# A change to a kernel

A Trainium2 kernel in raw Bass. Each change is traced through the code before it is run; then its result is given, and at the end why.

## The inputs

From the reference program:

~~~python
D_MODEL = 2048
BATCH = 1
SEQ = 256
DEPTH = 1
DEC_BATCH = 8
DEC_SEQ = 1
PAST_LEN = 256
PAGE_SIZE = 128
N_META = 16
SB_HEADS = 16
SB_HEAD_DIM = 64
D_ATTN = SB_HEADS * SB_HEAD_DIM
SB_SCALE = SB_HEAD_DIM ** -0.5
SB_BIAS_INIT = -7.0
Q_BLOCK = 128
D_CONV = D_MODEL // 2
CONV_WIDTH = 31
PEER_HEADS = 8
PEER_N_KEYS = 128
PEER_N_EXPERTS = PEER_N_KEYS * PEER_N_KEYS
PEER_QUERY_DIM = 256
PEER_HALF = PEER_QUERY_DIM // 2
PEER_TOPK = 16
PEER_TOKEN_CHUNK = 128
IN_COLS = 3 * D_ATTN + 2 * D_CONV + 2 * D_MODEL
SPLITS = (D_ATTN, 2 * D_ATTN, 3 * D_ATTN, 3 * D_ATTN + 2 * D_CONV, 3 * D_ATTN + 2 * D_CONV + D_MODEL)
RMS_EPS = 1e-6
LN_EPS = 1e-5
kernel_name = "hybrid_stickbreak_conformer_peer_step"
_drawn_inputs = setup_inputs
def setup_inputs(seed: int = 0) -> dict:
    key = jax.random.key(seed)
    ks = jax.random.split(key, 24)
    n_pages = PAST_LEN // PAGE_SIZE
    n_used = DEC_BATCH * n_pages
    n_pool = n_used + (n_used + 3) // 4
    f32 = jnp.float32
    def nrm(k, shape, scale):
        return jax.random.normal(k, shape, f32) * scale
    page_table = jax.random.permutation(ks[0], n_pool)[:n_used].reshape(DEC_BATCH, n_pages).astype(jnp.int32)
    return {
        'x_prompt': nrm(ks[1], (BATCH, SEQ, D_MODEL), 1.0),
        'x_sample': nrm(ks[2], (DEC_BATCH, DEC_SEQ, D_MODEL), 1.0),
        'cache_k': nrm(ks[3], (DEPTH, n_pool, PAGE_SIZE, SB_HEADS, SB_HEAD_DIM), 1.0),
        'cache_v': nrm(ks[4], (DEPTH, n_pool, PAGE_SIZE, SB_HEADS, SB_HEAD_DIM), 1.0),
        'state_conv': nrm(ks[5], (DEPTH, DEC_BATCH, CONV_WIDTH - 1, D_CONV), 0.5),
        'page_table': page_table,
        'meta_tokens': nrm(ks[6], (N_META, D_MODEL), 1.0),
        'norm_mix_g': 1.0 + nrm(ks[7], (DEPTH, D_MODEL), 0.02),
        'w_in': nrm(ks[8], (DEPTH, D_MODEL, IN_COLS), D_MODEL ** -0.5),
        'sb_bias': SB_BIAS_INIT + nrm(ks[22], (DEPTH, SB_HEADS), 0.1),
        'w_dw': nrm(ks[9], (DEPTH, CONV_WIDTH, D_CONV), CONV_WIDTH ** -0.5),
        'b_dw': nrm(ks[10], (DEPTH, D_CONV), 0.02),
        'conv_ln_g': 1.0 + nrm(ks[11], (DEPTH, D_CONV), 0.02),
        'conv_ln_b': nrm(ks[12], (DEPTH, D_CONV), 0.02),
        'w_branch_attn': nrm(ks[13], (DEPTH, D_ATTN, D_MODEL), D_ATTN ** -0.5),
        'w_branch_conv': nrm(ks[14], (DEPTH, D_CONV, D_MODEL), D_CONV ** -0.5),
        'w_out': nrm(ks[15], (DEPTH, D_MODEL, D_MODEL), D_MODEL ** -0.5),
        'norm_ffn_g': 1.0 + nrm(ks[16], (DEPTH, D_MODEL), 0.02),
        'w_query': nrm(ks[17], (DEPTH, D_MODEL, PEER_HEADS * PEER_QUERY_DIM), D_MODEL ** -0.5),
        'sub_keys': nrm(ks[18], (DEPTH, 2, PEER_N_KEYS, PEER_HALF), PEER_HALF ** -0.5),
        'expert_u': nrm(ks[19], (DEPTH, PEER_N_EXPERTS, D_MODEL), D_MODEL ** -0.5),
        'expert_v': nrm(ks[20], (DEPTH, PEER_N_EXPERTS, D_MODEL), 0.5 * PEER_HEADS ** -0.5),
        'norm_final_g': 1.0 + nrm(ks[21], (D_MODEL,), 0.02),
    }
def setup_inputs(seed=0):
    import zlib
    import numpy as np
    out = dict(_drawn_inputs(seed))
    spreads = {}
    factors = {'cache_k': 3.058,
     'cache_v': 2.873,
     'sb_bias': 8.0,
     'b_dw': 3.749,
     'conv_ln_g': 4.952,
     'conv_ln_b': 5.439,
     'w_branch_attn': 2.854,
     'norm_ffn_g': 4.301,
     'norm_final_g': 2.759}
    for name, (base, spread) in spreads.items():
        noise = np.random.default_rng([zlib.crc32(name.encode()), seed]).standard_normal(out[name].shape)
        drawn = base * np.exp(spread * noise) if base else spread * noise
        out[name] = __import__('jax').numpy.asarray(drawn.astype(out[name].dtype))
    for name, factor in factors.items():
        out[name] = (out[name] * factor).astype(out[name].dtype)
    return out
~~~

## The kernel

This version passes the check below. Parts that the changes do not touch are left out, as marked.

~~~python
from contextlib import ExitStack
import concourse.bass as bass
from concourse import mybir
F32 = mybir.dt.float32
F32R = mybir.dt.float32r
U32 = mybir.dt.uint32
I32 = mybir.dt.int32
ACT = mybir.ActivationFunctionType
ALU = mybir.AluOpType
AX_X = mybir.AxisListType.X
P = 128
D = 2048
KD = D // P
SEQ, DEC, META = 256, 8, 16
LIVE = SEQ + DEC
NT = LIVE + META
HEADS, HD = 16, 64
DA = HEADS * HD
KA = DA // P
DC = 1024
KC = DC // P
TAPS = 31
PAGES = 2
PH, PK = 8, 16
NK = 128
RMS_EPS, LN_EPS = 1e-6, 1e-5
HALF = 8
QT = HALF // 2
RAW, SPLIT = 4, 4
AHEAD = 3
T_IN, T_BR, T_OUT, T_QRY = 72, 16, 16, 16
PAIR_ATT = 24
PAIR_Q, PAIR_V, PAIR_GLU, PAIR_IN = 4, 12, 20, T_IN // 2
PAIR_BR = PAIR_IN + T_BR // 2
PAIR_OUT = PAIR_BR + T_OUT // 2
PAIR_QRY = PAIR_OUT + T_QRY // 2
PAIR_U = PAIR_QRY + NK // 2
HEAD_SPLITS = 28
DEC_PAIRS = 3
SPARE_TILE = 80
GT = 4
TG = 32
TD = LIVE - TG
PARTS = P // TG
TT = 3
NEG_BIG = -3.0e38
MASKED = -1.0e30
def spread(ap, at, count):
    wide = ap.unsqueeze(at)
    shape = list(wide.shape)
    shape[at] = count
    return wide.broadcast_to(shape)
def trunk(nc, *args):
    with ExitStack() as ctx:
        program(nc, ctx, *args)
def program(nc, ctx, weights, xT, gains, u_tiles, expert_v, v_rows, cache_k, cache_v, stateT, page_table, sb_bias,
          w_dwT, conv_vecs, sub_keysT, yT, kvT, conv_p, conv_s):
    at = {}
    base = 16512
    def place(name, offset, shape, dt=F32):
        size = 4
        for n in shape[1:]:
            size *= n
        t = nc.alloc_sbuf_tensor_at(name, shape, dt, offset=base + offset)
# ... lines 65 to 73 stand in the diff
    bias = place("bias", at["gain"], [P, HEADS])
    eps = place("eps", at["bias"], [P, 2])
    pages = place("pages", at["eps"], [P, DEC * PAGES], I32)
    page_f = place("page_f", at["pages"], [P, DEC * PAGES])
    part = place("part", at["page_f"], [P, 2])
    rows = place("rows", at["part"], [P, DEC * PAGES], I32)
    neg_tri = place("neg_tri", at["rows"], [P, P])
    neg_ones = place("neg_ones", at["neg_tri"], [P, P])
    mask = place("mask", at["neg_ones"], [P, P])
    pen = place("pen", at["mask"], [P, P])
    dw = place("dw", at["pen"], [P, KC, TAPS])
    cvec = place("cvec", at["dw"], [P, 3, KC])
    early = at["cvec"]
    ust = [place(f"ust{b}", at["rows"] + 1056 * b, [P, LIVE]) for b in range(2)]
    sums = place("sums", at["ust1"], [P, 2, TT, PH])
    gch = place("gch", at["sums"], [P, 3, TG])
    gw = place("gw", at["gch"], [P, TG])
    gu = place("gu", at["gw"], [P, TG])
    same = place("same", at["gu"], [P, TG])
    poff = place("poff", at["same"], [P, 2])
    assert at["poff"] <= early
    X = 38400
    assert early <= X
    gates = place("gates", X, [P, 2 * KD, LIVE])
    h2 = [place("h2_hi", X, [P, KD, LIVE], F32R), place("h2_lo", X + 16896, [P, KD, LIVE], F32R)]
    Y = X + 33792
    x = place("x", Y, [P, KD, NT])
    yc = place("yc", at["x"], [P, KC, LIVE])
    attn = place("attn", at["yc"], [P, KA, LIVE])
    qkv = place("qkv", at["attn"], [P, 3 * KA, NT])
    work = place("work", at["qkv"], [P, 4, NT])
    rstd = place("rstd", at["work"], [P, NT])
    root = place("root", at["rstd"], [P, NT])
    tmp = place("tmp", at["root"], [P, NT])
    Z = at["tmp"]
    h = [place("h_hi", Z, [P, KD, NT], F32R), place("h_lo", Z + 17920, [P, KD, NT], F32R)]
    PADC = TAPS - 1
    cv = place("cv", at["h_lo"], [P, KC, PADC + META + SEQ])
    st = place("st", at["cv"], [P, KC * DEC * PADC + PADC])
    sg = place("sg", at["st"], [P, NT])
    stp = place("stp", at["sg"], [P, DEC, PADC])
    stn = place("stn", at["stp"], [P, KC, DEC])
    sqs = place("sqs", Z + 17920, [P, KD, NT])
    qb = [place("qb0", X, [P, DA]), place("qb1", X + 11 * 1056, [P, DA])]
    prod = place("prod", at["qb0"], [P, DA])
    q8 = place("q8", at["qb0"], [DEC, DA])
    zd = place("zd", X + 8 * 1056, [P, DEC, PAGES, HEADS])
    ed = place("ed", at["zd"], [P, DEC, PAGES, HEADS])
    sd = place("sd", at["ed"], [P, DEC, PAGES, HEADS])
    assert at["sd"] <= X + 11 * 1056 and at["qb1"] <= X + 16 * 1056
    ring = place("ring", X + 16 * 1056, [P, 4, DA])
    assert at["ring"] <= Y
    GH = 4
    ZW, ZM = GH * 384, 256
    z = place("z", Y, [P, ZW + ZM])
    e = place("e", at["z"], [P, ZW + ZM])
    vn = place("vn", at["e"], [P, 2, 2, P])
    vb = place("vb", at["vn"], [GH * META, 2, P])
    assert at["vb"] <= at["x"]
    sp_ = place("sp_", at["stn"], [P, ZW + ZM])
    kvbd = place("kvbd", at["sp_"], [P, 2 * KA, GH * META])
    selb = place("selb", at["kvbd"], [P, 7 * META])
    tri16 = place("tri16", at["selb"], [GH * META, GH * META])
    m16 = place("m16", at["tri16"], [GH * META, GH])
    bm4 = place("bm4", at["m16"], [GH * META, HEADS // GH, GH])
    bm = place("bm", at["bm4"], [GH * META, HEADS // GH])
    heads8 = place("heads8", at["bm"], [P, 2, 2, 2])
    sel = place("sel", at["heads8"], [P, 2, 2])
    mk16 = place("mk16", at["sel"], [P, HEADS])
    assert at["mk16"] <= 212800
    epad = place("epad", at["stn"], [P, DEC * PAGES, 32])
    vm = [place("vm0", at["epad"], [P, DA]), place("vm1", at["z"], [P, DA])]
    assert at["vm0"] <= at["sp_"] and at["vm1"] <= at["e"]
    QK = at["attn"]
    at_p = [place("at_hi", QK, [P, KA, LIVE], F32R), place("at_lo", QK + 8448, [P, KA, LIVE], F32R)]
    cv_p = [place("cv_hi", QK + 16896, [P, KC, LIVE], F32R), place("cv_lo", QK + 25344, [P, KC, LIVE], F32R)]
    mx = [place("mx_hi", QK + 33792, [P, KD, LIVE], F32R), place("mx_lo", QK + 50688, [P, KD, LIVE], F32R)]
    t2 = place("t2", at["mx_lo"], [P, 2, LIVE])
    W2 = Y + 110592
    work2 = place("work2", W2, [P, 4, LIVE])
    acc2 = place("acc2", at["work2"], [P, LIVE])
    rstd2 = place("rstd2", at["acc2"], [P, LIVE])
    root2 = place("root2", at["rstd2"], [P, LIVE])
    tmp2 = place("tmp2", at["root2"], [P, LIVE])
    raw2 = [place("raw2_hi", QK, [P, KD, LIVE], F32R), place("raw2_lo", QK + 16896, [P, KD, LIVE], F32R)]
    W = place("W", Y, [P, NK, TD])
    cT = place("cT", at["W"], [P, 2, TD])
    wT = place("wT", at["cT"], [P, 2, TD], F32R)
    lhot = place("lhot", at["wT"], [P, 2, GT, NK], F32R)
    rhot = place("rhot", at["lhot"], [P, 2, GT, 2, NK], F32R)
    urg = place("urg", at["W"], [P, 2, 4, TD])
    gacc = place("gacc", at["urg"], [P, 2, HALF * P])
    gsel = place("gsel", Y, [P, 2, 2, PH * PK])
    scratch = place("scratch", Y, [P, NK * LIVE])
    assert at["gacc"] <= at["scratch"] and at["rhot"] <= at["scratch"]
    Wf = scratch[:]
    spare = SPARE_TILE * LIVE
    offs = [spare]
    def carve(n):
        a = offs[0]
        offs[0] += n
        return Wf[:, a:a + n]
    sc_all = carve(TT * 2 * PH * NK).rearrange("p (t q n) -> p t q n", t=TT, q=2 * PH)
    RT = 2
    sh = carve(RT * 2 * NK).rearrange("p (t q n) -> p t q n", t=RT, q=2)
    shd = carve(2 * NK).rearrange("p (t q n) -> p t q n", t=1, q=2)
    cand = carve(RT * PK * PK).rearrange("p (t a b) -> p t a b", t=RT, a=PK)
    eq = carve(RT * PK * PK).rearrange("p (t a b) -> p t a b", t=RT, a=PK)
    top1 = carve(RT * 2 * PK).rearrange("p (t q k) -> p t q k", t=RT, q=2)
    idx1 = carve(RT * 2 * PK).rearrange("p (t q k) -> p t q k", t=RT, q=2)
    idx1f = carve(RT * 2 * PK).rearrange("p (t q k) -> p t q k", t=RT, q=2)
    top2 = carve(RT * PK).rearrange("p (t k) -> p t k", t=RT)
    pos2 = carve(RT * PK).rearrange("p (t k) -> p t k", t=RT)
    pab = carve(2 * RT * PK).rearrange("p (q t k) -> p q t k", q=2, t=RT)
    pabf = carve(2 * RT * PK).rearrange("p (q t k) -> p q t k", q=2, t=RT)
    mod8 = carve(P)
    assert offs[0] <= NK * LIVE
    qry = Wf[:, 26 * LIVE:28 * LIVE].rearrange("p (q n) -> p q n", q=2)
    skT = Wf[:, 28 * LIVE:28 * LIVE + 2 * NK].rearrange("p (q n) -> p q n", q=2)
    chosen = place("chosen", at["scratch"], [P, 3, TT, PH, PK])
    gidx = place("gidx", at["chosen"], [P, 3, TG], I32)
    assert at["gidx"] <= 212800
    x2 = place("x2", X, [P, KD, LIVE])
    whl = [place(f"whl{s}", at["scratch"] + 1856 * s, [P, 2, TD], F32R) for s in range(2)]
    dist = place("dist", at["scratch"], [P, GT, NK])
    assert at["whl1"] <= at["chosen"] and at["dist"] <= at["scratch"] + 8 * TT * PH * PK
    fin = place("fin", at["x2"], [P, 4, LIVE])
    fin_r = place("fin_r", at["fin"], [P, 4, LIVE])
    half_sum = place("half_sum", at["x2"], [P, HALF, LIVE])
    assert at["half_sum"] <= at["fin_r"]
    gat = [place(f"gat{b}", at["fin_r"] + 4096 * b, [P, HALF * P]) for b in range(2)]
    assert at["gat1"] <= Y
    ps = ctx.enter_context(nc.psum_tensor("ps", [P, 8, 512], F32))
    u_dram = nc.dram_tensor("u_spill", [NK, P, LIVE], F32, kind="Internal").ap()
    u_rows = u_dram.rearrange("n p (t o) -> (n p t) o", o=1)
    g_dram = nc.dram_tensor("g_spill", [TG, 3, PH * PK], F32, kind="Internal").ap()
    q_dram = nc.dram_tensor("q_spill", [DEC, DA], F32, kind="Internal").ap()
    x2_dram = nc.dram_tensor("x2_spill", [P, KD, LIVE], F32, kind="Internal").ap()
    def sem(name):
        return ctx.enter_context(nc.semaphore(name))
    raw_in = [sem(f"raw_in{s}") for s in range(RAW)]
    hi_done, lo_done, mm_done = sem("hi_done"), sem("lo_done"), sem("mm_done")
    tile_free = [sem("tile_free0"), sem("tile_free1")]
    vec_step = sem("vec_step")
    act_step = sem("act_step")
    steps = {"vec": 0, "act": 0}
    def vchain(ins):
        steps["vec"] += 1
        ins.then_inc(vec_step, 1)
    def vwait(dve):
        dve.wait_ge(vec_step, steps["vec"])
    a_halves = weights
    def load_half(sp, c, s, src):
# ... lines 227 to 243 stand in the diff
        pe.wait_ge(hi_done, q0 + k + 2 * RAW + 1)
        for j in range(QT):
            a = hi[k % SPLIT][:, j]
            pe.matmul(out, a, rhs[0][:, first + j, 0:n], start=start and j == 0, stop=False)
            pe.matmul(out, a, rhs[1][:, first + j, 0:n], start=False, stop=False)
        pe.wait_ge(lo_done, q0 + k + 2 * RAW + 1)
        for j in range(QT):
            m = pe.matmul(out, lo[k % SPLIT][:, j], rhs[0][:, first + j, 0:n], start=False,
                          stop=stop and j == QT - 1)
        m.then_inc(mm_done, 1)
    def pe_tile(pe, i, b, rhs, n, bank=None):
        for r in range(4):
            quarter_products(pe, 8 * i, 4 * b + r, ps[:, b if bank is None else bank, 0:n], rhs, QT * r, n,
                             r == 0, r == 3)
    def pe_pairs(pe, first, last, rhs, n):
        with pe.Fori(first, last) as i:
            for b in range(2):
                pe.wait_ge(tile_free[b], i + 1)
                pe_tile(pe, i, b, rhs, n)
    def four(split, eng, i, b):
        for k in range(4 * b + AHEAD, 4 * b + AHEAD + 4):
            split(eng, 8 * i, k)
    def act_pairs(act, first, last, even, odd):
        with act.Fori(first, last) as i:
            for b, read in ((0, even), (1, odd)):
                four(split_hi, act, i, b)
                if read:
                    tile_done(act, i, b)
                    read(i)
    sq_ready, sq_used, sum_ready, root_ready = sem("sq_ready"), sem("sq_used"), sem("sum_ready"), sem("root_ready")
    norm_ready, norm_hi, norm_lo = sem("norm_ready"), sem("norm_hi"), sem("norm_lo")
    CALL = (None, 0, KC, KC + KD)
    CALL_N = KD
    def pool_sum(pool, total, slots, j, call, n):
        pool.wait_ge(sq_ready, call + j + 1)
        if j >= 2:
            pool.wait_ge(sq_used, call + j)
        nc.gpsimd.tensor_tensor(total[:, 0:n], slots[:, 0, 0:n] if j == 1 else total[:, 0:n], slots[:, j % 4, 0:n],
                                ALU.add).then_inc(sq_used, 2 if j == 1 else 1)
    def pe_sum(pe, total, call, tiles, n):
        pe.wait_ge(sq_used, call + tiles)
        pe.matmul(ps[:, 7, 0:n], ones[:], total[:, 0:n], start=True, stop=True).then_inc(sum_ready, 1)
    def act_root(act, rt, nth, dim, e, n, at_bank=7):
        act.wait_ge(sum_ready, nth)
        nc.scalar.activation(rt[:, 0:n], ps[:, at_bank, 0:n], ACT.Sqrt, bias=eps[:, e:e + 1],
                             scale=1.0 / dim).then_inc(root_ready, 1)
    def dve_rstd(dve, n, rt, rs, tp, nth, dim, e, at_bank=7):
        dve.wait_ge(root_ready, nth)
        vchain(nc.vector.reciprocal(rs[:, 0:n], rt[:, 0:n]))
        vwait(dve)
        vchain(nc.vector.tensor_scalar(rt[:, 0:n], ps[:, at_bank, 0:n], 1.0 / dim, eps[:, e:e + 1], ALU.mult, ALU.add))
        vchain(nc.vector.tensor_tensor(tp[:, 0:n], rs[:, 0:n], rs[:, 0:n], ALU.mult))
        vwait(dve)
        vchain(nc.vector.tensor_tensor(tp[:, 0:n], tp[:, 0:n], rt[:, 0:n], ALU.mult))
        vwait(dve)
        vchain(nc.vector.tensor_scalar(tp[:, 0:n], tp[:, 0:n], -0.5, 1.5, ALU.mult, ALU.add))
        vwait(dve)
        vchain(nc.vector.tensor_tensor(rs[:, 0:n], rs[:, 0:n], tp[:, 0:n], ALU.mult))
        vwait(dve)
    def norm_scaled(src, slots, s, j, g, rs, n):
        nc.vector.scalar_tensor_tensor(out=slots[:, s, 0:n], in0=src[:, j, 0:n],
                                       scalar=gain[:, g, j:j + 1] if isinstance(j, int) else gain[:, g, bass.ds(j, 1)],
                                       in1=rs[:, 0:n], op0=ALU.mult, op1=ALU.mult).then_inc(norm_ready, 1)
    def norm_hi_part(act, parts, slots, s, j, count, n):
        act.wait_ge(norm_ready, count + 1)
        nc.scalar.copy(parts[0][:, j, 0:n], slots[:, s, 0:n]).then_inc(norm_hi, 1)
    def norm_lo_part(dve, parts, slots, s, j, count, n):
        dve.wait_ge(norm_hi, count + 1)
        nc.vector.tensor_tensor(parts[1][:, j, 0:n], slots[:, s, 0:n], parts[0][:, j, 0:n].bitcast(F32),
                                ALU.subtract).then_inc(norm_lo, 1)
    def pe_tile_follow(pe, i, b, rhs, n, ready, count):
        for r in range(4):
            pe.wait_ge(ready, count + QT * (r + 1))
            quarter_products(pe, 8 * i, 4 * b + r, ps[:, b, 0:n], rhs, QT * r, n, r == 0, r == 3)
    x_in = [sem(f"x_in{c}") for c in range(4)]
    gain_in, vec_in, const_ready = sem("gain_in"), sem("vec_in"), sem("const_ready")
    raw_h_hi, raw_h_lo = sem("raw_h_hi"), sem("raw_h_lo")
    fill0, glu_done = sem("fill0"), sem("glu_done")
    x_sq, x_sum, st_free, st_new = sem("x_sq"), sem("x_sum"), sem("st_free"), sem("st_new")
    rows_ready, part_ready, out_done, kv_done = sem("rows_ready"), sem("part_ready"), sem("out_done"), sem("kv_done")
# ... lines 324 to 362 left out
    with nc.Block() as block:
        @block.sync
        def _(sp):
            sp.dma_start(gain[:], gains).then_inc(gain_in, 16)
            for c in range(4):
                sp.dma_start(x[:, QT * c:QT * c + QT], xT[:, QT * c:QT * c + QT]).then_inc(x_in[c], 16)
                sp.dma_start(raw[:, c].rearrange("p a b -> p (a b)"), a_halves[c]).then_inc(raw_in[c], 16)
# ... lines 370 to 372 left out
            def stream(first, last):
                with sp.Fori(first, last) as i:
                    for s in range(RAW):
# ... lines 376 to 389 left out
        def _(pool):
# ... lines 391 to 395 left out
            nc.gpsimd.memset(ident[:], 0.0).then_inc(const_ready, 1)
# ... lines 397 to 403 left out
            nc.gpsimd.affine_select(out=ident[:], in_=ident[:], compare_op=ALU.not_equal, fill=1.0, base=0,
# ... lines 405 to 474 left out
        def _(act):
            act.sem_inc(hi_done, 2 * RAW)
# ... lines 477 to 481 left out
            for c in range(4):
                act.wait_ge(x_in[c], 16)
                for j in range(QT * c, QT * c + QT):
# ... lines 485 to 489 left out
            def copy_out(b):
                def f(i):
                    nc.scalar.copy(qkv[:, 2 * i + b, :], ps[:, b, 0:NT]).then_inc(tile_free[b], 1)
# ... lines 493 to 496 left out
            def gate_out(i, b):
                nc.scalar.copy(gates[:, 2 * (i - PAIR_GLU) + b, :], ps[:, b, 0:LIVE]).then_inc(tile_free[b], 1)
# ... lines 499 to 569 left out
            for g in range(NG):
# ... lines 571 to 595 left out
                if g == NG - 1:
# ... lines 597 to 601 left out
                    nc.scalar.copy(at_p[0][:, 0:KA // 2], attn[:, 0:KA // 2]).then_inc(at_hi, 1)
# ... lines 603 to 605 left out
        def _(pe):
            pe.sem_inc(o_done, 1)
            pe.sem_inc(mm_done, SPLIT)
# ... lines 609 to 615 left out
            for j in range(QT):
                m = pe.matmul(ps[:, 7, 0:NT], ones[:], sqs[:, j, :], start=j == 0, stop=j == QT - 1)
# ... lines 618 to 626 left out
            for j in range(KA):
                m = pe.transpose(ps[0:DEC, 2 + j // 4, P * (j % 4):P * (j % 4) + P], qkv[:, j, SEQ:LIVE], ident[:])
# ... lines 629 to 637 left out
            def values(g):
                pe.wait_ge(o_done, g + 1)
                for blk in range(2):
                    for j in range(2):
                        m = pe.transpose(ps[:, 5, P * (2 * blk + j):P * (2 * blk + j) + P], qkv[:, 2 * KA + 2 * g + j, P * blk:P * blk + P],
                                         ident[:])
                m.then_inc(vt_ready, 1)
                for j in range(2):
                    pe.transpose(ps[0:GH * META, 7, ZM + P * j:ZM + P * j + P], kvbd[:, KA + 2 * g + j, :],
                                 ident[:])
# ... lines 648 to 742 left out
        def _(dve):
            dve.sem_inc(lo_done, 2 * RAW)
            dve.sem_inc(glu_done, 1)
            dve.wait_ge(gain_in, 16)
            for c in range(4):
                dve.wait_ge(x_in[c], 16)
                for j in range(QT * c, QT * c + QT):
                    dve.wait_ge(raw_h_hi, j + 1)
                    nc.vector.scalar_tensor_tensor(out=h2[1][:, j, :], in0=x[:, j, 0:LIVE], scalar=gain[:, 0, j:j + 1],
                                                   in1=h2[0][:, j, :].bitcast(F32), op0=ALU.mult,
                                                   op1=ALU.subtract).then_inc(raw_h_lo, 1)
# ... lines 754 to 761 left out
            def add_squares(into, more, squares, sums):
# ... lines 763 to 765 left out
                nc.vector.tensor_tensor(sqs[:, into:into + QT, :], sqs[:, into:into + QT, :],
                                        sqs[:, more:more + QT, :], ALU.add).then_inc(x_sum, 1)
            four(split_lo, dve, 0, 0)
            add_squares(0, QT, 2 * QT, 0)
            for t in range(1, 2 * PAIR_Q):
                for k in range(4):
                    step = 4 * (t - 2) + k
                    split_lo(dve, 8 * (t // 2), 4 * (t % 2) + AHEAD + k)
                    if t == 1 and k == 1:
                        add_squares(2 * QT, 3 * QT, KD, 0)
                    if t == 1 and k == 2:
                        add_squares(0, 2 * QT, KD, 2)
# ... lines 778 to 803 left out
            nc.vector.tensor_reduce(heads8[:].rearrange("p w g c -> p (w g c)"),
                                    ident[:].rearrange("p (b h) -> p b h", h=HEADS), AX_X, ALU.add)\
                .then_inc(pick_done, 1)
            nc.vector.tensor_reduce(mk16[:], ident[:].rearrange("p (b h) -> p h b", h=HEADS), AX_X, ALU.add)\
# ... lines 808 to 943 left out
            for t in range(GATE_TILES):
# ... lines 945 to 988 left out
                if t == GATE_TILES - 3:
                    dve.wait_ge(at_hi, 1)
                    nc.vector.tensor_tensor(at_p[1][:, 0:KA // 2], attn[:, 0:KA // 2],
                                            at_p[0][:, 0:KA // 2].bitcast(F32), ALU.subtract).then_inc(at_lo, 1)
# ... lines 993 to 1002 left out
    with nc.Block() as block:
        @block.sync
        def _(sp):
            sp.dma_start(x[:], xT).then_inc(x_back, 16)
            def stream(first, last):
                with sp.Fori(first, last) as i:
                    for s in range(RAW):
# ... lines 1010 to 1017 left out
            for s in range(RAW):
# ... lines 1019 to 1041 left out
        def _(act):
            js = slice(KA // 2, KA)
            nc.scalar.copy(at_p[0][:, js], attn[:, js]).then_inc(at_hi, 1)
# ... lines 1045 to 1048 left out
            for m in range(32):
# ... lines 1050 to 1067 left out
                if m in (23, 25):
                    js = slice(KC // 2 * ((m - 23) // 2), KC // 2 * ((m - 23) // 2 + 1))
                    act.wait_ge(silu_done, KC)
                    nc.scalar.copy(cv_p[0][:, js], yc[:, js]).then_inc(cv_hi, 1)
            with act.Fori(PAIR_CV, PAIR_BR) as i:
                for b in range(2):
# ... lines 1074 to 1076 left out
                    nc.scalar.copy(mx[0][:, bass.ds(2 * n, 2), :], gates[:, bass.ds(2 * n, 2), :]).then_inc(mx_hi, 1)
# ... lines 1078 to 1102 left out
        def _(pe):
            def branch_tile(i, b, rhs):
                for r in range(4):
                    quarter_products(pe, 8 * i, 4 * b + r, ps[:, 2 * b + r // 2, 0:LIVE], rhs,
                                     QT * (r % 2), LIVE, r % 2 == 0, r % 2 == 1)
            for n in range(8):
                i, b = PAIR_IN + n // 2, n % 2
                pe.wait_ge(tile_free[b], i + 1)
                if n == 0:
                    for r in range(4):
                        pe.wait_ge(at_lo, min(r + 1, 2))
                        quarter_products(pe, 8 * i, r, ps[:, r // 2, 0:LIVE], at_p, QT * (r % 2), LIVE,
# ... lines 1115 to 1143 left out
            def query_tile(i, b):
                pe.wait_ge(tile_free[b], i + 1)
                for r in range(4):
                    if r == 2:
                        scores(i if b else i - 1, 1 - b)
                    quarter_products(pe, 8 * i, 4 * b + r, ps[:, b, 0:LIVE], raw2, QT * r, LIVE, r == 0, r == 3)
# ... lines 1150 to 1155 left out
        def _(dve):
            js = slice(KA // 2, KA)
            dve.wait_ge(at_hi, 2)
            nc.vector.tensor_tensor(at_p[1][:, js], attn[:, js], at_p[0][:, js].bitcast(F32),
                                    ALU.subtract).then_inc(at_lo, 1)
            for m in range(32):
# ... lines 1162 to 1175 left out
                if m in (24, 26):
                    js = slice(KC // 2 * ((m - 24) // 2), KC // 2 * ((m - 24) // 2 + 1))
                    dve.wait_ge(cv_hi, (m - 24) // 2 + 1)
                    nc.vector.tensor_tensor(cv_p[1][:, js], yc[:, js], cv_p[0][:, js].bitcast(F32),
                                            ALU.subtract).then_inc(cv_lo, 1)
# ... lines 1181 to 1189 left out
            with dve.Fori(PAIR_CV, PAIR_BR) as i:
                for b in range(2):
# ... lines 1192 to 1201 left out
                    nc.vector.tensor_tensor(mx[1][:, bass.ds(2 * n, 2), :], gates[:, bass.ds(2 * n, 2), :],
                                            mx[0][:, bass.ds(2 * n, 2), :].bitcast(F32), ALU.subtract)\
                        .then_inc(mx_lo, 2)
            dve.wait_ge(x_back, 16)
            with dve.Fori(PAIR_BR, PAIR_OUT) as i:
                for b in range(2):
# ... lines 1208 to 1216 left out
                    nc.vector.scalar_tensor_tensor(out=raw2[1][:, t, :], in0=x[:, t, 0:LIVE],
                                                   scalar=gain[:, 1, bass.ds(t, 1)],
                                                   in1=raw2[0][:, t, :].bitcast(F32), op0=ALU.mult,
                                                   op1=ALU.subtract).then_inc(raw2_lo, 1)
# ... lines 1221 to 1269 left out
    PAIR_H = PAIR_QRY + DEC_PAIRS
# ... lines 1271 to 1320 left out
    with nc.Block() as block:
        @block.sync
        def _(sp):
            def u_tiles_in(first, last):
                with sp.Fori(first, last) as i:
                    for s in range(RAW):
# ... lines 1327 to 1346 left out
            for s in range(RAW):
# ... lines 1348 to 1352 left out
            def stream(first, last):
                with sp.Fori(first, last) as i:
                    for s in range(RAW):
# ... lines 1356 to 1366 left out
            with sp.Fori(1, NK // 8 - 1) as i:
                for h in range(2):
                    for s in range(RAW):
# ... lines 1370 to 1374 left out
            with sp.Fori(0, NK // 4) as i:
                for s in range(RAW):
# ... lines 1377 to 1382 left out
        def _(pool):
# ... lines 1384 to 1399 left out
            pool.wait_ge(mm_done, 2 * C0 + SPLIT)
# ... lines 1401 to 1406 left out
        def _(act):
# ... lines 1408 to 1422 left out
            def w_part(c, p, i, k):
                if p == 0 and not (isinstance(i, int) and i == NK // 8 - 1 and k == 8):
                    act.wait_ge(w_mul, 2 * i + k // 4 + 1)
                act.wait_ge(mm_done, 2 * C0 + 2 * c + 2)
                nc.scalar.copy(whl[k % 2][:, 0], W[:, chunk(i, k), :]).then_inc(whi_done, 1)
# ... lines 1428 to 1463 left out
            def after_pass(p):
                if p == 0:
                    for n, m in enumerate((1, 0, 3, 2)):
                        act.wait_ge(mm_done, 2 * C0 + 2 * NK + SPLIT - 1 + n // 2)
                        if n % 2:
                            act.wait_ge(acc_hi, m + 1)
                        nc.scalar.copy(half_sum[:, 2 * m:2 * m + 2, :],
# ... lines 1471 to 1483 left out
            for m in range(4):
                act.wait_ge(acc_done, 4 + m + 1)
                nc.scalar.square(half_sum[:, 2 * m:2 * m + 2, :], x2[:, HALF + 2 * m:HALF + 2 * m + 2, :]).then_inc(fin_sq, 1)
            act_root(act, fin_r[:, 0], 4, D, 0, LIVE, bank(0))
            act.wait_ge(fin_sq, HALF + 4)
            for j in range(HALF, KD):
                scaled(j)
        @block.vector
        def _(dve):
# ... lines 1493 to 1496 left out
            def lo_next(q0, n=1):
                for _ in range(n):
                    split_lo(dve, q0, AHEAD + seen["split"])
                    seen["split"] += 1
            def top16(rows, tiles, scores, out, q0, base):
# ... lines 1502 to 1504 left out
                def best8(dst, idx, src):
                    lo_next(q0)
                    step(nc.vector.max(dst, src))
                    lo_next(q0)
# ... lines 1509 to 1519 left out
                lo_next(q0)
# ... lines 1521 to 1526 left out
                for t in range(tiles):
                    part_, v, ix = cand[rows, t].rearrange("p a b -> p (a b)"), top2[rows, t], pos2[rows, t]
                    lo_next(q0)
# ... lines 1530 to 1534 left out
                    lo_next(q0)
# ... lines 1536 to 1538 left out
                lo_next(q0)
# ... lines 1540 to 1548 left out
                for q in range(2):
                    lo_next(q0)
# ... lines 1551 to 1553 left out
                    lo_next(q0)
                    after()
                    step(nc.vector.tensor_tensor(m, m, spread(idx1f[rows, ts, q, :], 2, PK), ALU.mult))
                    lo_next(q0)
# ... lines 1558 to 1560 left out
            q0 = 8 * PAIR_QRY
            lo_next(q0)
            dve.wait_ge(shd_in, 16 * PH)
            dve.wait_ge(rows_zero, 1)
            top16(slice(0, DROWS), 1, shd, lambda q: chosen[0:DROWS, q, 2:3, 0:1, :], q0, 0)
            assert seen["split"] <= 8 * DEC_PAIRS
            lo_next(q0, 8 * DEC_PAIRS - seen["split"])
            DEC_STEPS = seen["steps"]
            seen["steps"] = 0
            for hd in range(PH):
                if hd % 2 == 0:
                    q0 = 8 * PAIR_H + HEAD_SPLITS * hd
# ... lines 1573 to 1577 left out
                top16(slice(0, P), RT, sh, lambda q: chosen[:, q, 0:RT, hd:hd + 1, :], q0, base)
                lo_next(q0, HEAD_SPLITS * (hd % 2 + 1) - seen["split"])
            sc = chosen[:, 2]
            def soft_first():
                nc.vector.tensor_copy(sums[:, 0], sc[:, :, :, 0]).then_inc(soft, 1)
                dve.wait_ge(soft, 1)
                nc.vector.tensor_tensor(sc, sc, spread(sums[:, 0], 3, PK), ALU.subtract).then_inc(soft, 1)
# ... lines 1585 to 1591 left out
            def transposed():
# ... lines 1593 to 1597 left out
                nc.vector.tensor_tensor(wT[:, 1], ps[:, 4, 0:TD], wT[:, 0].bitcast(F32), ALU.subtract).then_inc(ch_done, 1)
                dve.wait_ge(ch_done, 4)
            def sel_from_choices():
                nc.vector.tensor_scalar(poff[:, 0:1], part[:, 0:1], float(TD - 104), None, ALU.add).then_inc(sel_made, 1)
                nc.vector.tensor_tensor(mod8.rearrange("p (h t) -> p h t", t=DEC),
                                        ident[:].rearrange("p (h t) -> p h t", t=DEC),
# ... lines 1604 to 1619 left out
                nc.vector.tensor_reduce(same[:], ident[:].rearrange("p (r t) -> p t r", t=TG), AX_X, ALU.add)
# ... lines 1621 to 1645 left out
            def w_part(c, p, i, k):
                dve.wait_ge(whi_done, c + 1)
                dve.wait_ge(mm_done, 2 * C0 + 2 * c + 2)
                nc.vector.tensor_tensor(whl[k % 2][:, 1], W[:, chunk(i, k), :], whl[k % 2][:, 0].bitcast(F32),
                                        ALU.subtract).then_inc(wlo_done, 1)
# ... lines 1651 to 1656 left out
            def between(p, i, k):
# ... lines 1658 to 1685 left out
                elif isinstance(i, int) and i == LATE + 1 and k == 3:
                    dve.wait_ge(fin_sq, HALF)
                    nc.vector.tensor_reduce(ust[0][:], half_sum[:].rearrange("p j t -> p t j"), AX_X, ALU.add)\
                        .then_inc(half_total, 1)
            def after_pass(p):
                if p == 0:
                    dve.wait_ge(x2_in, 16 * KD)
                def hi_part(m):
                    a = HALF * p + 2 * m
                    nc.vector.tensor_tensor(x2[:, a:a + 2, 0:TD], x2[:, a:a + 2, 0:TD], ps[:, bank(2 * m):bank(2 * m) + 2, 0:TD],
                                            ALU.add).then_inc(acc_hi, 1)
                def lo_part(m):
                    a = HALF * p + 2 * m
# ... lines 1699 to 1701 left out
                for m in (0, 2):
                    dve.wait_ge(mm_done, 2 * C0 + 2 * NK * (p + 1) + SPLIT - 1 + m // 2)
# ... lines 1704 to 1745 left out
            for q in range(4):
                dve.wait_ge(fin_gain, HALF if q < 2 else KD if q == 3 else KD - 4)
# ... lines 1748 to 1750 left out
        def _(pe):
# ... lines 1752 to 1755 left out
            for t, n in ((0, P), (1, TD - P)):
                for q in range(3):
                    m = pe.transpose(ps[:, 2 + q, P * t:P * t + n],
                                     chosen[0:n, q, t].rearrange("p h k -> p (h k)"), ident[0:n, 0:n])
# ... lines 1760 to 1769 left out
            with pe.Fori(0, GP) as p:
                i = p + PAIR_G
                for c in range(2):
                    pe.wait_ge(tile_free[c], i + 1)
                    for r in range(4):
                        quarter_products(pe, 8 * i, 4 * c + r, ps[:, c, 0:LIVE], h2, QT * r, LIVE, r == 0, r == 3)
# ... lines 1776 to 1778 left out
            def f(c, k, start, stop, again=False):
                pe.wait_ge(wlo_done, c + 1)
                for r in range(2):
                    pe.wait_ge(hi_done, 2 * C0 + 2 * c + r + 2 * RAW + 1)
                    a, b = hi[(2 * k + r) % SPLIT], lo[(2 * k + r) % SPLIT]
                    for j in range(QT):
                        if again and j % 2 == 0:
                            pe.wait_ge(acc_hi, (QT * r + j) // 2 + 1)
# ... lines 1787 to 1789 left out
                        pe.matmul(ps[:, bank(QT * r + j), 0:2 * TD], a[:, j], whl[k % 2][:].rearrange("p a n -> p (a n)"),
                                  start=start, stop=False, skip_group_check=True)
                    pe.wait_ge(lo_done, 2 * C0 + 2 * c + r + 2 * RAW + 1)
                    for j in range(QT):
                        m = pe.matmul(ps[:, bank(QT * r + j), 0:TD], b[:, j], whl[k % 2][:, 0], start=False, stop=stop,
                                      skip_group_check=True)
                    m.then_inc(mm_done, 1)
            pe.wait_ge(g_used, GROUPS + 2)
            for p in range(2):
# ... lines 1799 to 1803 left out
                for k in range(4):
                    if k == 3:
                        pe.wait_ge(gat_used, TG * (p + 1) + 1)
                        for j in range(HALF):
# ... lines 1808 to 1813 left out
            for j in range(HALF):
                pe.wait_ge(fin_sq, HALF + j // 2 + 1)
                m = pe.matmul(ps[:, bank(0), 0:LIVE], ones[:], half_sum[:, j, :], start=False, stop=j == HALF - 1)
# ... lines 1817 to 1830 left out
def kernel(**inputs):
# ... lines 1832 to 1834 left out
    def tiles(w):
        k, c = w.shape
        return w.reshape(k // (HALF * P), HALF, P, c // P, P).transpose(3, 0, 2, 1, 4)
# ... lines 1838 to 1850 left out
    u = a["expert_u"][0].reshape(NK, NK, 2, HALF, P).transpose(1, 2, 4, 3, 0)
    arrays = {
        "weights": weights.reshape(-1, P, HALF * P),
        "xT": columns(tokens).transpose(0, 2, 1),
        "gains": columns(np.stack([a["norm_mix_g"][0], a["norm_ffn_g"][0], a["norm_final_g"]])),
        "u_tiles": u.reshape(-1, P, HALF * P),
# ... lines 1857 to 1877 left out
~~~

## The check

Each version is built for the chip and then run in the instruction-level simulator with its race detector on. The run must end, and the outputs must be finite and agree with the reference within bounds. A version can fail by a data race, a semaphore race, a deadlock, NaN or inf, wrong values, a read of memory that it has not written, or a refusal by the build. The simulator fills memory that was never written with NaN and refuses most reads of bytes that still belong to an earlier tile.

## Change 1, to the kernel above

~~~diff
--- before.py
+++ after.py
@@ -65,9 +65,11 @@
         at[name] = -(-(offset + size) // 32) * 32
         return t
     raw = place("raw", 0, [P, RAW, HALF, P])
-    hi = [place(f"hi{s}", at["raw"] + 2048 * s, [P, QT, P], F32R) for s in range(SPLIT)]
-    lo = [place(f"lo{s}", at["hi3"] + 2048 * s, [P, QT, P], F32R) for s in range(SPLIT)]
-    ident = place("ident", at["lo3"], [P, P])
+    hi_half = [place(f"hi_half{s}", at["raw"] + 4096 * s, [P, HALF, P], F32R) for s in range(2)]
+    lo_half = [place(f"lo_half{s}", at["hi_half1"] + 4096 * s, [P, HALF, P], F32R) for s in range(2)]
+    hi = [hi_half[s // 2][:, QT * (s % 2):QT * (s % 2) + QT] for s in range(SPLIT)]
+    lo = [lo_half[s // 2][:, QT * (s % 2):QT * (s % 2) + QT] for s in range(SPLIT)]
+    ident = place("ident", at["lo_half1"], [P, P])
     ones = place("ones", at["ident"], [P, P])
     iota = place("iota", at["ones"], [P, P])
     gain = place("gain", at["iota"], [P, 3, KD])
@@ -227,17 +229,17 @@
         sp.wait_ge(hi_done, 2 * c + 2)
         sp.wait_ge(lo_done, 2 * c + 2)
         sp.dma_start(raw[:, s].rearrange("p a b -> p (a b)"), src).then_inc(raw_in[s], 16)
-    def raw_quarter(k):
-        return raw[:, k // 2 % RAW, QT * (k % 2):QT * (k % 2) + QT]
     def split_hi(act, q0, k):
-        act.wait_ge(raw_in[k // 2 % RAW], 2 * q0 + 16 * (k // (2 * RAW)) + 16)
-        act.wait_ge(mm_done, q0 + k + 1)
-        nc.scalar.copy(hi[k % SPLIT][:], raw_quarter(k)).then_inc(hi_done, 1)
+        if k % 2:
+            act.wait_ge(raw_in[k // 2 % RAW], 2 * q0 + 16 * (k // (2 * RAW)) + 16)
+            act.wait_ge(mm_done, q0 + k + 1)
+            nc.scalar.copy(hi_half[k // 2 % 2][:], raw[:, k // 2 % RAW]).then_inc(hi_done, 2)
     def split_lo(dve, q0, k):
-        dve.wait_ge(hi_done, q0 + k + 2 * RAW + 1)
-        dve.wait_ge(mm_done, q0 + k + 1)
-        nc.vector.tensor_tensor(lo[k % SPLIT][:], raw_quarter(k), hi[k % SPLIT][:].bitcast(F32),
-                                ALU.subtract).then_inc(lo_done, 1)
+        if k % 2:
+            dve.wait_ge(hi_done, q0 + k + 2 * RAW + 1)
+            dve.wait_ge(mm_done, q0 + k + 1)
+            nc.vector.tensor_tensor(lo_half[k // 2 % 2][:], raw[:, k // 2 % RAW], hi_half[k // 2 % 2][:].bitcast(F32),
+                                    ALU.subtract).then_inc(lo_done, 2)
     def tile_done(eng, i, b):
         eng.wait_ge(mm_done, 8 * i + 4 * b + 4 + SPLIT)
     def quarter_products(pe, q0, k, out, rhs, first, n, start, stop):
~~~

### Trace

1. The diff, hunk by hunk.
- Hunk 1: the four `hi{s}` and four `lo{s}` tensors of 2048 bytes per partition become `hi_half0/1` and `lo_half0/1`, shape `[P, HALF, P]` F32R, 4096 bytes each. `hi[s]` and `lo[s]` become slices of them. `ident` is placed after `lo_half1`.
- Hunk 2: `raw_quarter` is removed. `split_hi` and `split_lo` emit nothing for even `k`. For odd `k` they process a whole `raw` slot into `hi_half[k // 2 % 2]` or `lo_half[k // 2 % 2]` and increment `hi_done` or `lo_done` by 2. The waits on `raw_in`, `mm_done` and `hi_done` keep their formulas.

2. Layout. Before: 4 × 2048 = 8192 bytes for `hi` and 8192 for `lo`. After: 2 × 4096 for each. `at["lo_half1"]` equals the old `at["lo3"]`, so `ident` and all later tensors keep their addresses. `hi[1]` is columns 4..7 of `hi_half0`, which is byte offset 2048, as before.

3. Operands. `hi[k % SPLIT][:, j]` now indexes an access pattern `[P, QT, P]` and gives `[P, P]` in F32R. The copy has output `[P, 8, P]` and input `raw[:, slot]` `[P, 8, P]`. The subtract has three SBUF operands of that shape, all starting at partition 0. Each is legal for its engine.

4. Data mapping. Quarter n = q0 + k used slot `k % 4` and raw slot `k // 2 % 4`, columns `QT * (k % 2)`. Now odd k writes half `k // 2 % 2` from raw slot `k // 2 % 4`, covering quarters k−1 and k. For k = 5: half 0, raw slot 2, slots 0 and 1, which are quarters 4 and 5. The mapping agrees as long as q0 is a multiple of 8.

5. Does `hi_done` still count correctly? It starts at `act.sem_inc(hi_done, 2 * RAW)` = 8. After the split at odd n it holds 8 + n + 1. PE waits `hi_done >= q0 + k + 9`. For quarter 0 it needs 9, and the count jumps 8 → 10 at split 1. For quarter 1 it needs 10. For quarter 4 it needs 13, reached at split 5 (14). Even quarters thus wait on the split at n + 1, which writes their bytes. ScalarE alone increments `hi_done` and VectorE alone `lo_done`, each with one initial `sem_inc` and then only on compute instructions, so every wait on these two has one increment that first meets it.

6. Write after read on the halves. `mm_done` starts at `SPLIT` = 4, so value m + 5 means quarter m is multiplied. The split at odd n waits for `mm_done >= n + 1`, which means quarters up to n − 4 are done. It overwrites the slots of quarters n − 5 and n − 4. For n = 5: wait 6, quarters 0 and 1 done, half 0 overwritten. The Trainium skill, "PSUM — Partial Sum Buffer", states that matmuls complete in program order, so the increment on the last `lo` matmul covers the `hi` reads too. DVE's earlier read of the same `hi` half precedes `lo_done`, which PE awaits before that last matmul. That hazard is closed by `act.wait_ge(mm_done, q0 + k + 1)`.

7. Raw slot reuse. `load_half` waits `hi_done >= 2 * c + 2` and the same on `lo_done`. For c = 4: value 10, the split at n = 1, which read half 0 in raw slot 0. For c = 5: value 12, split 3, slot 1. The thresholds are even and land exactly on the new increments.

8. Is every quarter split before its engine blocks on PE? `four` runs k from `4 * b + 3` to `4 * b + 6`. For tile T (quarters 4T..4T+3) it emits only 4T+3 and 4T+5; 4T+4 and 4T+6 emit nothing. Then `tile_done` waits `mm_done >= 4T + 8`, meaning quarter 4T+3 is done. That needs split 4T+3, already emitted. Split 4T+5 waits for quarter 4T+1, which needs split 4T+1 from the previous group and `tile_free[b]`, incremented after tile T−2. For T = 0: splits 3 and 5, wait 8. For T = 1: splits 7 and 9, wait 12. Split 7 waits for quarter 3, done by then. Quarter 4T+6 is now delayed to the next group, but belongs to tile T+1, whose `tile_done` follows that group. No cycle forms in `act_pairs`.

9. Prologue. The splits for k = 0..2 stand in left-out lines. Through the helper, k = 1 writes half 0 and k = 2 emits nothing. Quarter 2 comes with split 3, the first call of `four(split_lo, dve, 0, 0)`, whose wait `mm_done >= 4` is met by the initial value. The `raw_in` wait for k = 3 is slot 1 at 16, the same slot that k = 2 awaited.

10. DVE start-up loop: `split_lo(dve, 8 * (t // 2), 4 * (t % 2) + AHEAD + k)`. For t = 1 the quarters are 7, 8, 9, 10, with work at 7 and 9. `add_squares` follows quarters 8 and 9 and has its own waits in left-out lines. At each point DVE blocks on the same or fewer semaphores than before. The only new dependency is PE's even quarter n on split n + 1. A cycle needs a wait, placed between calls n and n + 1, on quarter n or later. Calls run three ahead of the tile, so a wait after call 4T+6 concerns at most quarter 4T+3.

11. `lo_next` sections. `split_lo(dve, q0, AHEAD + seen["split"])` starts at k = 3. With `8 * DEC_PAIRS` = 24 calls it ends at k = 26, and the next section starts at global 27. For heads, `q0 = 8 * PAIR_H + HEAD_SPLITS * hd` with even hd is a multiple of 56, hence of 8, so parity of k equals parity of n. Head boundaries fall after 28 calls, k = 30, again of the form 4T+6. The waits at those boundaries are left out.

12. Last phase. `f` waits `hi_done >= 2 * C0 + 2 * c + r + 9` and uses slot `(2 * k + r) % SPLIT`; r = 0 now waits on the split of r = 1. `w_part` waits `mm_done >= 2 * C0 + 2 * c + 2`, meaning quarter 2·C0 + 2c − 3 is done, an odd quarter from chunk c − 2. Where chunk c's `w_part` stands among the splits is left out. With splits three ahead, the split 2·C0 + 2c − 3 lies well before it. `after_pass` waits for `mm_done >= 2·C0 + 2·NK + 3` and then + 4, that is quarters 254 and 255 of the pass. The passing code already needed split 255 emitted before the second wait; whether it precedes the first is in lines not printed, and the three-ahead pattern places it earlier.

13. Tail. A final even call that is dropped concerns a quarter past the last odd one; the quarter total is even, so the last real quarter is odd and gets its own split.

14. Neighbours and removed waits. The even calls lose their waits on `raw_in`, `hi_done` and `mm_done`; the next odd call repeats each at an equal or higher value before touching `raw`, `hi` or `lo`. Could other work have leaned on an even call's `mm_done >= n + 1`? The printed readers of PSUM carry their own waits (for example `tile_done`, `after_pass`). Consecutive copies on ScalarE write different halves, and DVE reads `hi_half` only after `hi_done`.

15. Weighing. Layout, mapping, counts and raw reuse all close on printed lines. The riskiest new access is the whole-half overwrite of `hi_half[k // 2 % 2]`, closed by `act.wait_ge(mm_done, q0 + k + 1)` at odd k. A hang would need a left-out wait between an even call and its odd successor, on the even call's quarter or a later one, and the printed loops show none. The forecast is that the version passes.

Verdict before the run: it passes the check (chance of passing: 72 in 100).

### Result

The version passed the check. It also gave the right result on a Trainium2 chip.

## Why change 1 passed

A near version read memory that it had not written, or went out of bounds:

~~~text
RuntimeError: Attempt to read data for sbuf tensor hi0_50 (id: 7) accessed memory that's potentially conflicting with
  - hi_half0_58 (line 64, 
~~~

From that version to this one:

~~~diff
--- before.py
+++ after.py
@@ -66,9 +66,9 @@
         return t
     raw = place("raw", 0, [P, RAW, HALF, P])
-    hi = [place(f"hi{s}", at["raw"] + 2048 * s, [P, QT, P], F32R) for s in range(SPLIT)]
-    lo = [place(f"lo{s}", at["hi3"] + 2048 * s, [P, QT, P], F32R) for s in range(SPLIT)]
     hi_half = [place(f"hi_half{s}", at["raw"] + 4096 * s, [P, HALF, P], F32R) for s in range(2)]
-    lo_half = [place(f"lo_half{s}", at["hi3"] + 4096 * s, [P, HALF, P], F32R) for s in range(2)]
-    ident = place("ident", at["lo3"], [P, P])
+    lo_half = [place(f"lo_half{s}", at["hi_half1"] + 4096 * s, [P, HALF, P], F32R) for s in range(2)]
+    hi = [hi_half[s // 2][:, QT * (s % 2):QT * (s % 2) + QT] for s in range(SPLIT)]
+    lo = [lo_half[s // 2][:, QT * (s % 2):QT * (s % 2) + QT] for s in range(SPLIT)]
+    ident = place("ident", at["lo_half1"], [P, P])
     ones = place("ones", at["ident"], [P, P])
     iota = place("iota", at["ones"], [P, P])
~~~

The counts stay as they were. `hi_done` starts at `2 * RAW` = 8 and reads n + 9 after the split at odd n, which is what PE's `q0 + k + 2 * RAW + 1` needs. The wait `mm_done >= q0 + k + 1` at odd k covers quarters n − 5 and n − 4, the two slots that are overwritten.

The easiest place to break is naming. ScalarE now writes `hi_half[k // 2 % 2][:]`, while the matmuls read `hi[k % SPLIT][:, j]`. The line `hi = [hi_half[s // 2][:, QT * (s % 2):QT * (s % 2) + QT] ...]` makes both the same tensor, and the `lo` line does likewise.

The near version kept `place(f"hi{s}", at["raw"] + 2048 * s, ...)` beside `hi_half{s}` at `at["raw"] + 4096 * s`. That gave two tensors over the same bytes. No printed line wrote `hi0` under its own name, so its read, likely PE's first matmul on it, met bytes of `hi_half0`, as the message says.

The rule comes from the check and the message: in the simulator most reads must name the tensor that wrote the bytes. The addresses coincide, so a chip would likely read the right data (not run).

The trace in hindsight. Step 6 decided it: the odd split's `mm_done` wait covers both overwritten slots. Steps 1 and 3 noted that `hi[s]` and `lo[s]` become slices, but no step named this as the line that keeps writer and reader under one tensor, which is where the near version failed. Steps 9 to 13 rested partly on left-out lines or a guess: the prologue splits, the waits in `add_squares` and at head boundaries, the place of `w_part`, split 255 and the even quarter total. The run ended and passed, which settles the doubt about a hang for this version.

To carry over. When a change widens a write to a new tensor placed over the bytes of older ones, check that every reader's name is a slice of the tensor now written. When increments merge into steps of 2, recount each wait on that semaphore and the slots that one wait must now free.
